# A change to a kernel

A Trainium2 kernel in raw Bass. Each change is traced through the code before it is run; then its result is given, and at the end why.

## The inputs

From the reference program:

~~~python
D_MODEL = 1024
BATCH = 1
SEQ = 1024
DEPTH = 2
CHUNK = 64
CONV_W = 4
EPS = 1e-6
F32 = jnp.float32
GDN_HEADS = 4
GDN_DK = 128
GDN_DV = 128
GDN_W = GDN_HEADS * GDN_DV
SSD_HEADS = 16
SSD_P = 64
SSD_N = 128
SSD_GROUPS = 2
SSD_W = SSD_HEADS * SSD_P
RET_HEADS = 4
RET_DK = 128
RET_DV = 128
RET_W = RET_HEADS * RET_DV
ROPE_BASE = 10000.0
MIX_W = GDN_W + SSD_W + RET_W
GDN_SIZES = [GDN_HEADS * GDN_DK, GDN_HEADS * GDN_DK, GDN_W, GDN_W, GDN_HEADS, GDN_HEADS]
SSD_SIZES = [SSD_W, SSD_GROUPS * SSD_N, SSD_GROUPS * SSD_N, SSD_W, SSD_HEADS]
RET_SIZES = [RET_HEADS * RET_DK, RET_HEADS * RET_DK, RET_W, RET_W]
IN_SIZES = GDN_SIZES + SSD_SIZES + RET_SIZES
N_IN = sum(IN_SIZES)
GDN_CONV_CH = 2 * GDN_HEADS * GDN_DK + GDN_W
SSD_CONV_CH = SSD_W + 2 * SSD_GROUPS * SSD_N
kernel_name = "hybrid_gdn_ssd_retention_parallel_groups"
_drawn_inputs = setup_inputs
def setup_inputs(seed: int = 0) -> dict:
    key = jax.random.key(seed)
    ks = jax.random.split(key, 16)
    nrm = jax.random.normal
    def inv_softplus_dt(k, shape):
        dt = jnp.exp(jax.random.uniform(k, shape, F32, np.log(1e-3), np.log(1e-1)))
        return dt + jnp.log(-jnp.expm1(-dt))
    return {
        "x": nrm(ks[0], (BATCH, SEQ, D_MODEL), F32),
        "pre_norm": 1.0 + 0.05 * nrm(ks[1], (DEPTH, D_MODEL), F32),
        "post_norm": 1.0 + 0.05 * nrm(ks[2], (DEPTH, D_MODEL), F32),
        "w_in": nrm(ks[3], (DEPTH, D_MODEL, N_IN), F32) * D_MODEL ** -0.5,
        "gdn_conv": nrm(ks[4], (DEPTH, CONV_W, GDN_CONV_CH), F32) * CONV_W ** -0.5,
        "gdn_A_log": jnp.log(jax.random.uniform(ks[5], (DEPTH, GDN_HEADS), F32, 1.0, 16.0)),
        "gdn_dt_bias": inv_softplus_dt(ks[6], (DEPTH, GDN_HEADS)),
        "gdn_norm": 1.0 + 0.05 * nrm(ks[7], (DEPTH, GDN_DV), F32),
        "ssd_conv": nrm(ks[8], (DEPTH, CONV_W, SSD_CONV_CH), F32) * CONV_W ** -0.5,
        "ssd_conv_b": 0.02 * nrm(ks[9], (DEPTH, SSD_CONV_CH), F32),
        "ssd_A_log": jnp.log(jax.random.uniform(ks[10], (DEPTH, SSD_HEADS), F32, 1.0, 16.0)),
        "ssd_dt_bias": inv_softplus_dt(ks[11], (DEPTH, SSD_HEADS)),
        "ssd_D": 1.0 + 0.1 * nrm(ks[12], (DEPTH, SSD_HEADS), F32),
        "ssd_norm": 1.0 + 0.05 * nrm(ks[13], (DEPTH, SSD_W), F32),
        "ret_norm": 1.0 + 0.05 * nrm(ks[14], (DEPTH, RET_DV), F32),
        "w_out": nrm(ks[15], (DEPTH, MIX_W, D_MODEL), F32) * MIX_W ** -0.5,
    }
def setup_inputs(seed=0):
    import zlib
    import numpy as np
    out = dict(_drawn_inputs(seed))
    spreads = {}
    factors = {'gdn_norm': 2.947, 'ret_norm': 3.054, 'ssd_conv_b': 3.076}
    for name, (base, spread) in spreads.items():
        noise = np.random.default_rng([zlib.crc32(name.encode()), seed]).standard_normal(out[name].shape)
        drawn = base * np.exp(spread * noise) if base else spread * noise
        out[name] = __import__('jax').numpy.asarray(drawn.astype(out[name].dtype))
    for name, factor in factors.items():
        out[name] = (out[name] * factor).astype(out[name].dtype)
    return out
~~~

## The kernel

This version passes the check below. Parts that the changes do not touch are left out, as marked.

~~~python
from contextlib import ExitStack
import numpy as np
import concourse.bass as bass
from concourse import mybir
ALU = mybir.AluOpType
ACT = mybir.ActivationFunctionType
F32 = mybir.dt.float32
F32R = mybir.dt.float32r
P = 128
D, SEQ, DEPTH = 1024, 1024, 2
HALF = 512
NT = HALF // P
KD = D // P
PARTS = DEPTH * SEQ // HALF
EPS = 1e-6
GH, SH, RH = 4, 16, 4
SG, SP = 2, 64
# ... lines 18 to 20 left out
NSM = GH + NDEC
LEVELS = 7
TAPS = 4
GROUPS = 4
PC = 256
N_GDN_PC, N_GZ, N_BC, N_SZ, N_SX, N_RET = 6, 2, 2, 2, 2, 8
PIECES = ([("gz", 0)] + [("gdn", i) for i in range(4)] + [("gz", 1)] + [("gdn", i) for i in range(4, N_GDN_PC)]
# ... lines 28 to 31 left out
W_RING = 2
Q = KD
SBUF = 224 * 1024 - 1
UNITS = D // PC
# ... lines 36 to 111 left out
def front_steps():
# ... lines 113 to 123 left out
    for p in range(PARTS):
        for i, piece in enumerate(PIECES):
            for half in range(2):
                last = p + 1 < PARTS and (i, half) == (len(PIECES) - 1, 1)
# ... lines 128 to 155 left out
def make_plan():
    mix = [s for p in range(PARTS) for s in mixing_steps(p)]
    front = front_steps()
    plan, at, outs, tail = [], {}, [], []
    clock = {"pe": 0, "act": 0, "dve": 0, "pool": 0, "port": 0, "dma": 0, "table": None}
    def run(engine, work, *after, shared=False):
        begin = max([clock[engine], clock["port"] if shared else 0] + [at.get(e, 0) for e in after])
        clock[engine] = begin + work
# ... lines 164 to 166 left out
    def act(work, *after, table=None):
        if table and table != clock["table"]:
            clock["table"] = table
            work += TABLE
        return run("act", work, *after)
    def dma(work, *after):
        return run("dma", work, *after) + 1700
    def load_piece(n, after=()):
        for half in range(2):
            at["w_in", n, half] = dma(MB if n // len(PIECES) % 2 else MB // 2, *after)
    def needs(step):
# ... lines 178 to 191 left out
        if k == "small_turn":
            return [("small", p)]
        if k == "small2":
            return [("small_turn", p)]
# ... lines 196 to 202 stand in the diff
            return [("small2", p)]
        if k == "gdn_p":
            return [("x", p, *r)]
# ... lines 206 to 213 left out
        if k == "gdn_fin1":
            return [("gdn_oo", p, r[0]), ("gate", p, AT["gz", r[0] // 2])]
        if k in ("gdn_fin2", "ret_fin2"):
            return [(k[:3] + "_squares", p, r[0])]
# ... lines 218 to 224 stand in the diff
            return [("silu", 24 * p + 19 + 4 * r[0])]
        if k == "ssd_l":
            return [("xt_ssd", p, *r)]
# ... lines 228 to 254 left out
    def play(step):
        k, p = step[:2]
        r = step[2:]
        after = needs(step)
        pe = lambda w: run("pe", w, *after, "banks")
        dve = lambda w, *e: run("dve", w, *e)
        both = lambda w, *e: run("dve", w, *e, shared=True)
        pool = lambda w, *e: run("pool", w, *e, shared=True)
        def mark(name, time):
            at[name] = time
        def put(name, time, engine, work):
            at["_"] = time
            at[name] = run(engine, work, "_")
        if k == "scale":
# ... lines 269 to 275 stand in the diff
        elif k == "split":
            n, j = len(PIECES) * p + r[0], r[1]
            mark(("w_hi", n, j), act(620, ("w_in", n, j // 2)))
# ... lines 279 to 330 left out
        elif k == "split_out":
            mark("n", act(1700, *after))
            mark(("unit", out_no(step)), both(1700, "n"))
            mark(("kept", out_no(step)), dma(MB, ("unit", out_no(step))))
        elif k == "out":
            mark("n", pe(UNIT))
# ... lines 337 to 344 stand in the diff
            mark(("et", p, r[0]), act(600, "n", table="exp"))
        elif k == "gdn_turn":
            mark("n", pe(12 * TURN))
# ... lines 348 to 364 left out
        elif k == "gdn_p":
# ... lines 366 to 370 left out
            if lv == LEVELS - 1:
                after = []
# ... lines 373 to 393 left out
        elif k == "gdn_fin1":
            mark("n", dve(650, *after))
            both(650, "n")
# ... lines 397 to 405 stand in the diff
                mark("n", act(560, "n"))
                mark(("mixT", p, r[0], t), dve(640, "n"))
        elif k == "bc_turn":
# ... lines 409 to 416 left out
        elif k == "ssd_l":
            mark("x", both(600, *after))
            pool(1050, "x")
# ... lines 420 to 426 stand in the diff
            mark("y", pe(8 * LINE))
            if NT * g + c + 2 < NT * SG:
                at["lg_in", p, (NT * g + c + 2) // NT, (c + 2) % NT] = dma(MB // 2, "y")
# ... lines 430 to 473 left out
        if t == 1:
            load_piece(0)
    clock["dma"] += MB
# ... lines 477 to 484 stand in the diff
        times = []
        for j, tag in enumerate(tags):
# ... lines 487 to 490 left out
    def emit(step):
# ... lines 492 to 500 left out
        if step[0] == "gdn_x0":
            at["emptied", ("gdn_turn", *step[1:], "v")] = clock["dve"] + 60
# ... lines 503 to 536 stand in the diff
        if k == "ret_turn" and r[0] == 0 and ("ssd_norm3", p, SG - 1) not in done:
            return False
        return need is None or need in done
# ... lines 540 to 542 left out
    while mix_at < len(mix) or front_at < len(front) or outs or turns or any(sides.values()):
# ... lines 544 to 553 left out
        step = mix[mix_at] if mix_at < len(mix) and known(mix[mix_at]) else None
        if step and due(step) <= now + NEAR:
            mix_at += 1
# ... lines 557 to 562 stand in the diff
        unit = outs[0] if outs and ("small", smalls) in done and (outs[0][2] or not outs[0][1] or ("final", outs[0][1] - 1, NT - 1) in done) and (outs[0][1] % 2 or ("split_out", *outs[0][1:4]) in done) else None
        if unit and unit[1:3] == (PARTS - 1, GROUPS - 2):
            if front_at < len(front) and not stuck and len(outs) <= KEEP or front_at == len(front) and step and wait < HOLD:
                unit = None
        if unit and due(unit) <= now + NEAR and (late or stuck or wait > OUT_WAIT and apart >= APART):
# ... lines 568 to 573 left out
        elif front_needs and front_needs[0] and front_needs[0][0] in ("split", "rescale"):
# ... lines 575 to 582 left out
def emptied_by_act(step, tag):
    k = step[0]
    return (k in ("small", "small2", "cum_turn", "x_turn") or k == "gdn_p" and tag != step
# ... lines 586 to 598 stand in the diff
def out_no(step):
    return (step[1] * GROUPS + step[2]) * UNITS + step[3]
def unit_split_no(u):
    return u - GROUPS * UNITS * ((u // (GROUPS * UNITS) + 1) // 2)
# ... lines 603 to 607 left out
    return sum(32 for m in range(n % W_RING, n + 1, W_RING) if m // len(PIECES) % 2 == 0)
# ... lines 609 to 627 left out
def frees(p, i, half):
    need = []
    n = slot_of(p, i, half)
    if n is not None and n >= SLOTS:
# ... lines 632 to 638 stand in the diff
def no_state(step):
    return step[1] % 2 == 0 and step[3] == 0
def bank_uses(step):
# ... lines 642 to 656 left out
    if k == "gdn_gram":
        return [("mix", (*step, j)) for j in range(2)]
# ... lines 659 to 665 stand in the diff
        return [("mix", (*step, c)) for c in range(NT)]
    if k == "ssd_y":
# ... lines 668 to 675 left out
def hybrid_kernel(nc, x, w_in, w_small, w_out, cons, rope, pars, rows, post_norm, out):
# ... lines 677 to 686 left out
    wo_split = nc.dram_tensor("wo_split", (GROUPS * UNITS, 2, P, 4 * PC), F32, kind="Internal").ap()
    cum_rows = nc.dram_tensor("cum_rows", (PARTS, NT * NDEC, P), F32, kind="Internal").ap()
    w_split = nc.dram_tensor("w_split", (len(PIECES), 2, P, KD * PC), F32, kind="Internal").ap()
    with ExitStack() as ctx:
        def sb(name, *shape, dtype=F32):
            return ctx.enter_context(nc.sbuf_tensor(name, [P, *shape], dtype))
        def sem(name):
# ... lines 694 to 705 stand in the diff
        nega = sb("nega", DEPTH, NDEC)
        rp = sb("rp", ROPE)
        hT_hi, hT_lo = sb("hT_hi", KD, HALF, dtype=F32R), sb("hT_lo", KD, HALF, dtype=F32R)
        w_hi = sb("w_hi", W_RING, KD * PC, dtype=F32R)
        raw = sb("raw", 2, 3 + HALF)
# ... lines 711 to 720 stand in the diff
        st_r = sb("st_r", RH, P)
        beta = sb("beta", NT, GH)
# ... lines 723 to 754 left out
        small = flat[:, 3072:3072 + NT * NSM].rearrange("p (t n) -> p t n", t=NT)
# ... lines 756 to 759 left out
        filled = [sem(f"filled{b}") for b in range(8)]
        emptied = [sem(f"emptied{b}") for b in range(8)]
        loaded = sem("consts_loaded")
        w_in_sem = [[sem(f"piece_loaded{i}_{j}") for j in range(2)] for i in range(W_RING)]
# ... lines 764 to 770 stand in the diff
        pars_in, rows_in, later = sem("pars_loaded"), sem("rows_loaded"), sem("later_consts_loaded")
        xf_in = sem("xf_loaded")
        cum_stored, et_in = sem("cum_rows_stored"), sem("gdn_rows_loaded")
        lg_in = [sem(f"ssd_rows_loaded{i}") for i in range(2)]
        x_stored = [sem(f"x_stored{t}") for t in range(NT)]
        rope_in, post_in = sem("rope_loaded"), sem("post_loaded")
        act_step, dve_step, pool_step = sem("act_step"), sem("dve_step"), sem("pool_step")
# ... lines 778 to 784 left out
        S = {n: sem(n) for n in names}
# ... lines 786 to 791 left out
        def bank(tag):
            return ps[:, bank_of[tag], :]
        def bank4(tag, n=NT):
            return bank(tag).rearrange("p (c n) -> p c n", c=n)
        def wait_filled(eng, tag):
            eng.wait_ge(filled[bank_of[tag]], use_of[tag] + 1)
        def wait_emptied(eng, tag):
            eng.wait_ge(emptied[bank_of[tag]], use_of[tag] + 1)
        def empty(ins, tag):
            ins.then_inc(emptied[bank_of[tag]], 1)
# ... lines 802 to 819 left out
        where = {s: i for i, s in enumerate(plan)}
        units, loads = [], []
        for s in plan:
            if s[0] == "split_small":
                units.append(("small", s[1]))
# ... lines 825 to 836 stand in the diff
            p, i = divmod(n, len(PIECES))
            release = ("proj", *divmod(n - W_RING, len(PIECES)), 1, Q - 1)
# ... lines 839 to 841 left out
        for n in range(PARTS * NT):
            p, t = divmod(n, NT)
            release = [where["norm", (n - 2) // NT, (n - 2) % NT]] if n >= NT else [-6 if n < 2 else -4]
            if p and t < 2:
                release.append(where["ssd_y", p - 1, SG - 1, NT - 1])
# ... lines 847 to 857 stand in the diff
            loads.append((where["gdn_decay", p, 0], p, ("rope", p)))
            loads.append((where["cum_turn", p], p, ("cum_store", p)))
# ... lines 860 to 870 left out
        def slot_wait(eng, n):
# ... lines 872 to 874 left out
            if r[0] == "gdn_gram":
                wait_filled(eng, (*r, 1))
                eng.wait_ge(S["gdn_kq"], GH * r[1] + r[2] + 1)
            elif r[0] == "x_turn":
# ... lines 879 to 886 stand in the diff
            return (x if p < 2 else x1)[r:r + P, :]
# ... lines 888 to 893 stand in the diff
        def _(sp):
            for _, n, key in loads:
                kind, p = key[:2]
                if kind == "later":
                    sp.dma_start(con[:, C_LEV:], cons[:, C_LEV:]).then_inc(later, 16)
                    for l in range(1, DEPTH):
                        sp.dma_start(par[:, l, :], pars[l]).then_inc(later, 16)
                elif kind == "x":
# ... lines 902 to 905 left out
                    if p >= 2:
                        sp.wait_ge(x_stored[key[2]], 16 * (p - 1))
                    sp.dma_start(x_tile(n), x_rows(p, key[2])).then_inc(x_in[n if n < 4 else n % 2], 16)
                elif kind == "rest" and p == PARTS - 1:
                    wait_filled(sp, ("ret_o", p, RH - 1, NT - 1))
                    sp.dma_start(x_last(key[2]), x_rows(p, key[2])).then_inc(last_in[key[2]], 16)
# ... lines 912 to 919 stand in the diff
                        sp.wait_ge(S["f_done"], NT * p)
                    sp.dma_start(post[:], post_norm[p // 2].partition_broadcast(P)).then_inc(post_in, 16)
                elif kind == "rope":
                    if p:
                        sp.wait_ge(S["ret_sum"], 2 * RH * p)
# ... lines 925 to 950 left out
                elif kind == "in":
                    if n >= W_RING:
                        wait_filled(sp, ("proj", *divmod(n - W_RING, len(PIECES)), 1))
                        sp.wait_ge(w_kept[n % W_RING], kept_done(n - W_RING))
                    for j in range(2):
                        cols = slice(j * KD * PC // 2, (j + 1) * KD * PC // 2)
                        if p % 2 == 0:
                            sp.dma_start(wr[:, n % W_RING, cols], w_in[p // 2, key[2]][:, cols]).then_inc(w_in_sem[n % W_RING][j], 16)
                        else:
                            sp.dma_start(w_hi[:, n % W_RING, cols].bitcast(F32), w_split[key[2], 0][:, cols]).then_inc(w_in_sem[n % W_RING][j], 16)
                            sp.dma_start(w_lo[:, n % W_RING, cols].bitcast(F32), w_split[key[2], 1][:, cols]).then_inc(w_in_sem[n % W_RING][j], 16)
                elif kind == "keep":
                    sp.wait_ge(S["w_lo_ready"], 4 * split_no(n) + 4)
                    sp.dma_start(w_split[key[2], 0], w_hi[:, n % W_RING, :].bitcast(F32)).then_inc(w_kept[n % W_RING], 16)
                    sp.dma_start(w_split[key[2], 1], w_lo[:, n % W_RING, :].bitcast(F32)).then_inc(w_kept[n % W_RING], 16)
# ... lines 966 to 980 stand in the diff
                    k = (GROUPS - 1) * UNITS + n
                    hi, lo = tail_parts(n)
                    sp.dma_start(hi.bitcast(F32), wo_split[k, 0]).then_inc(tail_in[n], 16)
                    sp.dma_start(lo.bitcast(F32), wo_split[k, 1]).then_inc(tail_in[n], 16)
                else:
# ... lines 986 to 989 left out
                    if kind == "small":
                        sp.dma_start(wo[:, n % 2, 0:KD * NSM], w_small[p // 2].rearrange("p k n -> p (k n)")).then_inc(wo_in[n % 2], 16)
                    elif p % 2 == 0:
                        sp.dma_start(wo[:, n % 2, :], w_out[p // 2, key[2], key[3]]).then_inc(wo_in[n % 2], 16)
                    else:
                        k = out_no(key) % (GROUPS * UNITS)
                        sp.dma_start(wo_parts[:, n % 2, :].bitcast(F32), wo_split[k, 1]).then_inc(wo_in[n % 2], 16)
# ... lines 997 to 1001 left out
        def wsm_parts(p):
            r, n = unit_no["small", p] % 2, KD * NSM
            both = wo_parts[:, r, n:3 * n].rearrange("p (k e n) -> p k e n", k=KD, e=2)
            return wo[:, r, 0:n].rearrange("p (k n) -> p k n", k=KD), both
        @block.tensor
        def _(pe):
            last_use = {}
            def opened(tag):
                if use_of[tag]:
                    pe.wait_ge(emptied[bank_of[tag]], use_of[tag])
                return bank(tag)
            def close(ins, tag):
                ins.then_inc(filled[bank_of[tag]], 1)
            def mm(o, a, b, start=True, stop=True):
                return nc.tensor.matmul(o, a, b, start=start, stop=stop)
            def turn(o, a):
                return nc.tensor.transpose(o, a, ident)
            pe.wait_ge(loaded, 16)
            for s in plan:
# ... lines 1021 to 1030 left out
                elif k == "small":
                    b = opened(s)
                    both = wsm_parts(p)[1]
# ... lines 1034 to 1054 left out
                elif k == "proj":
                    i_, half, q = s[2], s[3], s[4]
                    n = len(PIECES) * p + i_
                    hi = w_hi[:, n % W_RING, :].rearrange("p (k n) -> p k n", k=KD)
                    lo = w_lo[:, n % W_RING, :].rearrange("p (k n) -> p k n", k=KD)
# ... lines 1060 to 1068 left out
                    for kk in ((q,) if wide else (k0, k0 + 1)):
                        if half == 0 and kk % 2 == 0 and (wide or v == 0):
                            if p % 2 == 0:
                                pe.wait_ge(S["w_lo_ready"], 4 * split_no(n) + kk // 2 + 1)
                            elif kk % 4 == 0:
                                pe.wait_ge(w_in_sem[n % W_RING][kk // 4], loads_done(n))
# ... lines 1075 to 1083 left out
                elif k == "out":
                    G, u, tp = s[2:]
                    k_out = out_no(s)
                    if k_out >= TAIL:
                        hi, lo = tail_parts(u)
                        if tp == 0:
# ... lines 1090 to 1104 stand in the diff
                                pe.wait_ge(S["wo_lo_ready"], 4 * unit_split_no(k_out) + kk + 1)
                            m_hi, m_lo = (m[:, kk, t * P:(t + 1) * P] for m in (mixT_hi, mixT_lo))
                            mm(o, m_hi, hi[:, kk, :], kk == 0, False)
# ... lines 1108 to 1110 left out
                elif k == "cum_turn":
                    wait_emptied(pe, ("small2", p))
# ... lines 1113 to 1179 left out
                elif k == "gdn_o":
# ... lines 1181 to 1186 left out
                    wait_emptied(pe, ("gdn_v", p, h, c))
                    b = opened(s)[:, 0:P]
                    close(mm(b, kdc[:, c, :], vhat[:, c % 2, :]), s)
# ... lines 1190 to 1199 stand in the diff
                        tag = (*s, t)
                        b = opened(tag)
                        for j in range(4):
# ... lines 1203 to 1290 left out
        def _(dve):
# ... lines 1292 to 1296 left out
            tt, ts, stt = nc.vector.tensor_tensor, nc.vector.tensor_scalar, nc.vector.scalar_tensor_tensor
# ... lines 1298 to 1310 left out
            for s in plan:
# ... lines 1312 to 1529 left out
                elif k == "gdn_fin3":
# ... lines 1531 to 1536 left out
                    tt(g, g, over_cols(ss[:, 6:10]), ALU.mult).then_inc(S["o_mixed"], 1)
# ... lines 1538 to 1543 left out
                elif k == "ret_fin3":
# ... lines 1545 to 1548 left out
                    wait_emptied(dve, ("proj", p, AT["ret", 2 * h + 1], 1))
                    chain(tt(g, g, over_cols(rs[:, 12:16]), ALU.mult))
# ... lines 1551 to 1556 stand in the diff
                        wait_filled(dve, tag)
                        dve.wait_ge(S["mix_hi"], NT * (GROUPS * p + s[2]) + t + 1)
# ... lines 1559 to 1569 stand in the diff
                    wait_filled(dve, s)
                    o = acc[:, 2 * tp:2 * tp + 2, u * PC:(u + 1) * PC]
# ... lines 1572 to 1577 left out
                    else:
                        wait_emptied(dve, ("out", p, G - 1, u, tp))
# ... lines 1580 to 1584 left out
                elif k == "ssd_y":
                    g, c = s[2:]
                    m = NT * (SG * p + g) + c
                    G = 4 * p + 1 + g
# ... lines 1589 to 1663 left out
        def _(act):
# ... lines 1665 to 1680 left out
            for s in plan:
# ... lines 1682 to 1701 left out
                elif k == "small_turn":
                    act.wait_ge(S["sm_abs"], p + 1)
                    A(sm_t[:, 1, :], sm_t[:, 5, :], ACT.Exp, scale=-1.0).then_inc(S["sm_exp"], 1)
                    A(beta[:], small[:, :, 0:GH], ACT.Exp, scale=-1.0).then_inc(S["sm_beta_exp"], 1)
                elif k == "split":
                    n, j = len(PIECES) * p + s[2], s[3]
                    if j == 0:
                        act.wait_ge(w_in_sem[n % W_RING][0], loads_done(n))
                        if n >= W_RING:
                            wait_filled(act, ("proj", *divmod(n - W_RING, len(PIECES)), 1))
                    if j == 2:
# ... lines 1713 to 1718 stand in the diff
                        wait_filled(act, tag)
                        A(mixT_hi[:, :, t * P:(t + 1) * P], bank4(tag), ACT.Copy).then_inc(S["mix_hi"], 1)
                elif k == "split_out":
                    u = ("out", *s[1:])
# ... lines 1723 to 1737 stand in the diff
                    A(both[:, :, 0], w, ACT.Copy).then_inc(S["wsm_hi_ready"], 1)
                elif k == "small2":
# ... lines 1740 to 1744 left out
                    A(dec[:, 1].rearrange("p t n -> p (t n)"), bank(s)[:, n:2 * n], ACT.Copy).then_inc(S["cum_ready"], 1)
# ... lines 1746 to 1751 left out
                elif k == "proj" and s[4] == Q - 1:
# ... lines 1753 to 1759 left out
                    if mt:
# ... lines 1761 to 1763 left out
                        if m == 0 and p:
                            act.wait_ge(S["ret_sum"], 2 * RH * p)
# ... lines 1766 to 1777 left out
                        ins.then_inc(S["conv_begun"], 1)
                        silu_at = (n, dst)
# ... lines 1780 to 1792 stand in the diff
                        A(v[:, 2 * half:2 * half + 2, :], b[:, :, 0:P], ACT.Copy)
                        empty(A(gate[:, G % 2, 2 * half:2 * half + 2, h * P:(h + 1) * P], b[:, :, P:2 * P], ACT.Silu), tag)
# ... lines 1795 to 1801 left out
                elif k == "gdn_turn":
# ... lines 1803 to 1807 left out
                    A(junk[:, 1, :], bank(tag), ACT.Square).then_inc(S["gdn_k_squares"], 1)
# ... lines 1809 to 1860 left out
                elif k == "ssd_norm1":
                    n = SG * p + s[2]
                    G = 4 * p + 1 + s[2]
# ... lines 1864 to 1870 left out
                elif k == "ssd_norm3":
                    n = SG * p + s[2]
                    G = 4 * p + 1 + s[2]
# ... lines 1874 to 1899 left out
        def _(pool):
# ... lines 1901 to 1907 left out
            for s in plan:
# ... lines 1909 to 1975 left out
                elif k == "split":
                    n, j = len(PIECES) * p + s[2], s[3]
                    pool.wait_ge(S["w_hi_ready"], 4 * split_no(n) + j + 1)
                    at = (slice(None), n % W_RING, slice(j * 512, (j + 1) * 512))
                    tt(w_lo[at], wr[at], w_hi[at], ALU.subtract)\
                        .then_inc(S["w_lo_ready"], 1)
                elif k == "split_small":
                    pool.wait_ge(S["wsm_hi_ready"], p + 1)
                    w, both = wsm_parts(p)
                    tt(both[:, :, 1], w, both[:, :, 0], ALU.subtract).then_inc(S["wsm_lo_ready"], 1)
def kernel(**inputs):
# ... lines 1987 to 1989 left out
    w, wo = f["w_in"], f["w_out"]
    at = np.cumsum([0, 512, 512, 512, 512, 4, 4, 1024, 256, 256, 1024, 16, 512, 512, 512, 512])
# ... lines 1992 to 2028 left out
~~~

## The check

Each version is built for the chip and then run in the instruction-level simulator with its race detector on. The run must end, and the outputs must be finite and agree with the reference within bounds. A version can fail by a data race, a semaphore race, a deadlock, NaN or inf, wrong values, a read of memory that it has not written, or a refusal by the build. The simulator fills memory that was never written with NaN and refuses most reads of bytes that still belong to an earlier tile.

## Change 1, to the kernel above

~~~diff
--- before.py
+++ after.py
@@ -196,7 +196,7 @@
         if k == "out":
             return [("mixT", p, r[0], 2 * r[2] + 1), ("unit", out_no(step))]
         if k == "split_out":
-            return [("raw", out_no(step)), ("kept", out_no(step) - 1)]
+            return [("raw", out_no(step)), ("kept", out_no(step) - 2)]
         if k in ("gdn_decay", "gdn_turn"):
             return [("et_in", p) if k == "gdn_decay" else ("silu", 24 * p + 3 * r[0] + 2)]
         if k == "cum_turn":
@@ -218,7 +218,7 @@
         if k in ("gdn_fin3", "ret_fin3"):
             return [(k[:3] + "_rstd", p, r[0])]
         if k == "mix_turn":
-            return [("mixed", p, r[0])]
+            return [("mixed", p, *r)]
         if k == "bc_turn":
             return [("silu", 24 * p + 15)]
         if k == "x_turn":
@@ -269,7 +269,7 @@
             mark(("sq", p, r[0]), act(1250, ("x_in", p, r[0])))
             mark(("sr", p, r[0]), pool(750, ("sq", p, r[0])))
         elif k == "rescale":
-            mark(("normed", p, r[0]), act(1150, *after))
+            mark(("normed", p, r[0]), act(1150, *after) + NORM_WAIT)
         elif k == "norm":
             mark("n", pe(8 * TURN))
             mark(("hT", p, r[0]), dve(3400, "n"))
@@ -337,8 +337,10 @@
             if r[2] == NT // 2 - 1:
                 u = out_no(step)
                 at["raw", u + 2] = dma(MB // 2, "n", ("kept", u))
-                if (u + 1) // (GROUPS * UNITS) % 2 and u + 1 < TAIL:
-                    at["unit", u + 1] = dma(MB // 2, "n", ("kept", u))
+                if (u + 2) // (GROUPS * UNITS) % 2 and u + 2 < TAIL:
+                    at["unit", u + 2] = dma(MB // 2, "n", ("kept", u))
+                if r[:2] == (GROUPS - 1, UNITS - 1):
+                    at["xf", p, 0] = clock["pe"] + 5500 if p < PARTS - 1 else 0
             mark(("acc", p, r[2]) if r[0] == GROUPS - 1 and r[1] == UNITS - 1 else "n", dve(640, "n"))
         elif k == "gdn_decay":
             mark("n", dve(1040, *after))
@@ -397,9 +399,15 @@
             mark(("gdn_squares", p, r[0]), act(600, "n"))
         elif k in ("gdn_fin2", "ret_fin2"):
             mark("n", dve(1000, *after))
-            mark((k[:3] + "_rstd", p, r[0]), pool(1010, "n"))
+            mark((k[:3] + "_rstd", p, r[0]), pool(1010, "n") + GATE_WAIT)
         elif k == "gdn_fin3":
-            mark(("mixed", p, 0), both(850, *after))
+            mark(("mixed", p, 0, r[0]), both(850, *after) + GATE_WAIT)
+        elif k == "mix_turn" and r[0] == 0:
+            mark("n", pe(4 * TURN) + 100)
+            mark("n", act(560, "n"))
+            mark("n", dve(640, "n"))
+            for t in range(NT):
+                at["mixT", p, 0, t] = at["n"]
         elif k == "mix_turn":
             for t in range(NT):
                 mark("n", pe(4 * TURN) + 100)
@@ -420,7 +428,7 @@
         elif k == "ssd_exp":
             mark(("ssd_exp", p, *r), act(3460, *after, table="exp"))
         elif k == "ssd_mask":
-            mark(("ssd_lg", p, *r), both(1200, *after))
+            mark(("ssd_lg", p, *r), both(1200, *after) + TABLE_WAIT)
         elif k == "ssd_y":
             g, c = r
             mark("z", pe(4 * LINE))
@@ -477,8 +485,13 @@
     load_piece(1)
     done, smalls = {("small", -1)}, -1
     sides = {k: [] for k in ("ssd", "fin", "norm", "post", "scale", "split", "unit")}
-    sides["unit"].append(("split_out", 0, 0, 0))
-    turns = [("mix_turn", p, g) for p in range(PARTS) for g in range(GROUPS)]
+    sides["unit"] += [("split_out", 0, 0, u) for u in range(2)]
+    order = []
+    def ring_free():
+        u = order[-2] if len(order) > 1 else None
+        return u is None or (u if u[0] == "small" else (*u, NT // 2 - 1)) in done
+    turns = [s for p in range(PARTS) for g in range(GROUPS)
+             for s in ([("mix_turn", p, g, h) for h in range(GH)] if g == 0 else [("mix_turn", p, g)])]
     held = []
     def bank_due(step):
         tags = [tag for pool, tag in bank_uses(step) if pool == "mix"]
@@ -503,34 +516,42 @@
         if step[0] == "split_small":
             nonlocal smalls
             smalls = step[1]
+            order.append(("small", step[1]))
+        if step[0] == "split_out" or step[0] == "out" and step[1] % 2 and step[4] == 0 and out_no(step) < TAIL:
+            order.append(("out", *step[1:4]))
         for chain, s in side_steps(step):
             sides[chain].append(s)
         if step[0] == "out" and step[4] == NT // 2 - 1:
-            p, u = divmod(out_no(step) + 1, GROUPS * UNITS)
+            p, u = divmod(out_no(step) + 2, GROUPS * UNITS)
             if p % 2 == 0 and p < PARTS:
                 sides["unit"].append(("split_out", p, *divmod(u, UNITS)))
         if step[0] == "mix_turn":
             if step[1:3] == (PARTS - 1, GROUPS - 1):
                 outs.extend(("out", *step[1:3], u, tp) for tp in range(NT // 2) for u in range(UNITS))
-            else:
+            elif step[2] or step[3] == GH - 1:
                 outs.extend(("out", *step[1:3], u, tp) for u in range(UNITS) for tp in range(NT // 2))
     def known(step):
         k, p = step[:2]
         r = step[2:]
         need = {"gdn_turn": lambda: half_after(p, AT["gdn", (3 * r[0] + 2) // 2], (3 * r[0] + 2) % 2),
                 "gdn_decay": lambda: ("cum_turn", p),
-                "split_out": lambda: ("small2", p) if r == (0, 0) else None,
+                "split_out": lambda: ("small2", p) if r == (0, 0) else ("final", p - 1, NT - 1) if r == (0, 1) and p
+                else ("split_small", p + 1) if r == (GROUPS - 1, 1) else None,
                 "gdn_p": lambda: ("gdn_fin1", p, r[0] - 1) if r[1:] == (1, 0) and r[0] else None,
                 "gdn_fin1": lambda: ("proj", p, AT["gz", r[0] // 2], 1, Q - 1),
                 "bc_turn": lambda: half_after(p, AT["bc", N_BC - 1], 1),
                 "x_turn": lambda: half_after(p, AT["sx", r[0], N_SX - 1], 1),
                 "ssd_l": lambda: ("gdn_fin1", p, GH - 1),
                 "ssd_y": lambda: ("ssd_mask", p, *r),
-                "mix_turn": lambda: (("gdn_fin3", p, GH - 1), ("ssd_norm3", p, 0), ("ssd_norm3", p, 1), ("ret_fin3", p, RH - 1))[r[0]],
+                "mix_turn": lambda: (("gdn_fin3", p, r[-1]), ("ssd_norm3", p, 0), ("ssd_norm3", p, 1), ("ret_fin3", p, RH - 1))[r[0]],
                 "ret_turn": lambda: ("proj", p, AT["ret", 2 * r[0] + 1], 1, Q - 1),
                 "ret_o": lambda: ("ret_fin3", p, r[0] - 1) if r[0] and not r[1] else None}.get(k)
         need = need and need()
+        if k == "final" and p < PARTS - 1:
+            need = ("out", p, GROUPS - 1, UNITS - 1, NT // 2 - 1)
         if k == "ssd_y" and ("proj", p, AT["sz", r[0], N_SZ - 1], 1, Q - 1) not in done:
+            return False
+        if k == "split_out" and not (ring_free() and out_no(step) == sum(u[0] == "out" for u in order)):
             return False
         if k == "x_turn" and r[0] == 0 and ("gdn_fin1", p, GH - 1) not in done:
             return False
@@ -557,6 +578,8 @@
             emit(step)
             continue
         front_needs = [n for n in front[front_at][1] if n not in done] if front_at < len(front) else [None]
+        if front_at < len(front) and front[front_at][0][0] == "split_small" and not ring_free():
+            front_needs.append(("ring", ))
         wait = due(step) - now if step else OUT_WAIT + 1
         late = not front_needs and due(front[front_at][0]) > now + LATE
         stuck = any(n and n[0] not in ("split", "rescale") for n in front_needs) or front_at == len(front)
@@ -586,13 +609,16 @@
             or (k, tag[-1]) in (("gdn_turn", "q"), ("gdn_s", "q"), ("bc_turn", 0), ("ret_turn", "k")))
 def half_after(p, i, half):
     return ("proj", p, i + half, 1 - half, Q - 1)
-OUT_WAIT = 3500
-LATE = 300
+GATE_WAIT = 0
+TABLE_WAIT = 1500
+NORM_WAIT = 3000
+OUT_WAIT = 1500
+LATE = 1000
 SPLIT_FROM = 6
-APART = 8
+APART = 12
 KEEP = 4
 HOLD = 500
-NEAR = 40
+NEAR = 0
 FAR = 1e12
 SLICE, LINE, TURN, UNIT, TABLE, MB = 705, 224, 109, 24 * 119, 1283, 3200
 TAIL = (PARTS * GROUPS - 1) * UNITS
@@ -632,7 +658,7 @@
         need.append(slot_reader(n - SLOTS))
     g = gate_of(p, i)
     if g is not None and g >= 2:
-        need.append(("mix_turn", (g - 2) // 4, (g - 2) % 4))
+        need.append(("mix_turn", p, 0, 2 * PIECES[i][2] + 1) if g % 4 == 2 else ("mix_turn", (g - 2) // 4, (g - 2) % 4))
     if PIECES[i][0] == "bc" and p:
         need.append(("ssd_y", p - 1, SG - 1, NT - 1))
     return need
@@ -659,7 +685,7 @@
     if k == "gdn_o":
         return ([("o", ("gdn_oo", *step[1:3]))] if step[3] == 0 else []) + [("mix", step)]
     if k == "mix_turn":
-        return [("mix", (*step, t)) for t in range(NT)]
+        return [("mix", (*step, t)) for t in range(NT)] if step[2] else [("mix", step)]
     if k == "bc_turn":
         return [("mix", (*step, j)) for j in range(2)]
     if k == "x_turn":
@@ -694,12 +720,15 @@
             return ctx.enter_context(nc.semaphore(name))
         ps = ctx.enter_context(nc.psum_tensor("ps", [P, 8, 512], F32))
         at = -(-(SBUF - nc.sbuf_bytes_remaining) // 32) * 32
-        sb("weights", W_RING * KD * PC + 2 * 4 * PC)
+        sb("weights", W_RING * KD * PC + 2 * 4 * PC + D)
         wr = nc.alloc_sbuf_tensor_at("w_loaded", [P, W_RING, KD * PC], F32, offset=at)
         w_lo = nc.alloc_sbuf_tensor_at("w_low", [P, W_RING, KD * PC], F32R, offset=at)
         at += 4 * W_RING * KD * PC
         wo = nc.alloc_sbuf_tensor_at("wo_loaded", [P, 2, 4 * PC], F32, offset=at)
         wo_parts = nc.alloc_sbuf_tensor_at("wo_parts", [P, 2, 4 * PC], F32R, offset=at)
+        at += 4 * 2 * 4 * PC
+        xfin = nc.alloc_sbuf_tensor_at("xfin", [P, D], F32, offset=at)
+        wo_hi_odd = nc.alloc_sbuf_tensor_at("wo_hi_odd", [P, 4 * PC], F32R, offset=at)
         con = sb("con", C_END)
         par = sb("par", DEPTH, Q_END)
         row = sb("row", DEPTH, R_END)
@@ -711,10 +740,10 @@
         halo = sb("halo", 24, 3)
         slot = sb("slot", SLOTS, 4 * HALF)
         bc = sb("bc", 4, HALF)
-        xfin, post = sb("xfin", D), sb("post", D)
+        post = sb("post", D)
         gate = sb("gate", 2, NT, 512)
         mixT_hi, mixT_lo = sb("mixT_hi", 4, HALF, dtype=F32R), sb("mixT_lo", 4, HALF, dtype=F32R)
-        wo_hi = sb("wo_hi", 4 * PC, dtype=F32R)
+        wo_hi = [sb("wo_hi", 4 * PC, dtype=F32R), wo_hi_odd]
         acc = sb("acc", NT, D)
         st_g = sb("st_g", GH, P)
         st_s = sb("st_s", SG, 512)
@@ -764,7 +793,8 @@
         w_kept = [sem(f"piece_kept{i}") for i in range(W_RING)]
         wo_in = [sem(f"unit_loaded{i}") for i in range(2)]
         wo_kept = [sem(f"unit_kept{i}") for i in range(2)]
-        wo_hi_in, wo_hi_kept = sem("unit_high_loaded"), sem("unit_high_kept")
+        wo_hi_in = [sem(f"unit_high_loaded{b}") for b in range(2)]
+        wo_hi_kept = [sem(f"unit_high_kept{b}") for b in range(2)]
         tail_in = [sem(f"last_unit_loaded{i}") for i in range(UNITS)]
         x_in = [sem(f"x_loaded{i}") for i in range(4)]
         last_in = [sem(f"x_last_loaded{i}") for i in range(NT)]
@@ -825,12 +855,13 @@
             if s[0] == "split_out" or s[0] == "out" and s[1] % 2 and s[4] == 0 and out_no(s) < TAIL:
                 units.append(("out", *s[1:4]))
         unit_no = {u: i for i, u in enumerate(units)}
-        out_before = lambda u: ("out", (out_no(u) - 1) // (GROUPS * UNITS), *divmod((out_no(u) - 1) % (GROUPS * UNITS), UNITS))
+        out_before = lambda u: ("out", (out_no(u) - 2) // (GROUPS * UNITS), *divmod((out_no(u) - 2) % (GROUPS * UNITS), UNITS))
         unit_use = lambda u: u if u[0] == "small" else (*u, NT // 2 - 1)
         for n, u in enumerate(units):
             loads.append((where[unit_use(units[n - 2])] if n >= 2 else -3 if u[0] == "small" else -1, n, u))
             if u[0] == "out" and u[1] % 2:
-                loads.append((where[(*out_before(u), NT // 2 - 1)], n, ("high", *u[1:])))
+                after_final = where["final", u[1] - 1, NT - 1] if u[2:] == (0, 1) else -1
+                loads.append((max(where[(*out_before(u), NT // 2 - 1)], after_final), n, ("high", *u[1:])))
             elif u[0] == "out":
                 loads.append((where[(*u, 0)], n, ("keep_unit", *u[1:])))
         for n in range(PARTS * len(PIECES)):
@@ -847,11 +878,11 @@
             if p >= 2:
                 release.append(where["final", p - 2, t])
             loads.append((max(release), n, ("x", p, t)))
-            loads.append((where["ret_o", p, RH - 1, NT - 1] if p == PARTS - 1 else where["final", p, t - 1] if t else where["mix_turn", p, 2],
+            loads.append((where["ret_o", p, RH - 1, NT - 1] if p == PARTS - 1 else where["final", p, t - 1] if t else where["out", p, GROUPS - 1, UNITS - 1, NT // 2 - 1],
                           n, ("rest", p, t)))
             loads.append((where["final", p, t], -1, ("store", p, t)))
         for u in range(UNITS):
-            loads.append((max(where["proj", PARTS - 1, len(PIECES) - 1, 1, Q - 1], where["out", PARTS - 1, GROUPS - 2, UNITS - 1, 0]),
+            loads.append((max(where["proj", PARTS - 1, len(PIECES) - 1, 1, Q - 1], where["out", PARTS - 1, GROUPS - 2, UNITS - 3, NT // 2 - 1]),
                           u, ("tail", PARTS - 1, u)))
         for p in range(PARTS):
             loads.append((where["mix_turn", p, 2], p, ("post", p)))
@@ -879,8 +910,11 @@
                 wait_filled(eng, (*r, NT - 1))
             else:
                 wait_filled(eng, r)
-        def gate_wait(eng, G):
-            if G >= 2:
+        def gate_wait(eng, G, p, piece):
+            if G % 4 == 2:
+                for h in range(2 * piece[2], 2 * piece[2] + 2):
+                    wait_filled(eng, ("mix_turn", p, 0, h))
+            elif G >= 2:
                 wait_filled(eng, ("mix_turn", (G - 2) // 4, (G - 2) % 4, NT - 1))
         def x_rows(p, t):
             r = (p % 2) * HALF + t * P
@@ -888,6 +922,8 @@
         def tail_parts(u):
             at = (slice(None), u // 2, slice(u % 2 * 4 * PC, (u % 2 + 1) * 4 * PC))
             return w_hi[at], w_lo[at]
+        def hi_kept(k):
+            return 16 * (unit_split_no(k) // 2 + 1)
         def kept_units(n):
             return sum(units[m][0] == "out" and units[m][1] % 2 == 0 for m in range(n % 2, n + 1, 2))
         @block.sync
@@ -912,8 +948,11 @@
                 elif kind == "rest":
                     if key[2]:
                         sp.wait_ge(S["f_done"], n)
-                    elif p:
-                        sp.wait_ge(S["f_done"], n)
+                    else:
+                        last = ("out", p, GROUPS - 1, UNITS - 1)
+                        wait_filled(sp, (*last, NT // 2 - 1))
+                        if p % 2 == 0:
+                            sp.wait_ge(wo_hi_kept[1], hi_kept(out_no(last)))
                     sp.dma_start(xfin[:], x_rows(p, key[2])).then_inc(xf_in, 16)
                 elif kind == "post":
                     if p:
@@ -966,15 +1005,17 @@
                 elif kind == "keep_unit":
                     k = out_no(key)
                     sp.wait_ge(S["wo_lo_ready"], 4 * unit_split_no(k) + 4)
-                    sp.dma_start(wo_split[k % (GROUPS * UNITS), 0], wo_hi[:].bitcast(F32)).then_inc(wo_hi_kept, 16)
+                    sp.dma_start(wo_split[k % (GROUPS * UNITS), 0], wo_hi[k % 2][:].bitcast(F32)).then_inc(wo_hi_kept[k % 2], 16)
                     sp.dma_start(wo_split[k % (GROUPS * UNITS), 1], wo_parts[:, n % 2, :].bitcast(F32)).then_inc(wo_kept[n % 2], 16)
                 elif kind == "high":
                     k = out_no(key)
                     before = out_before(key)
                     wait_filled(sp, (*before, NT // 2 - 1))
                     if before[1] % 2 == 0:
-                        sp.wait_ge(wo_hi_kept, 16 * (unit_split_no(k - 1) + 1))
-                    sp.dma_start(wo_hi[:].bitcast(F32), wo_split[k % (GROUPS * UNITS), 0]).then_inc(wo_hi_in, 16)
+                        sp.wait_ge(wo_hi_kept[k % 2], hi_kept(k - 2))
+                    if key[2:] == (0, 1):
+                        sp.wait_ge(S["f_done"], NT * p)
+                    sp.dma_start(wo_hi[k % 2][:].bitcast(F32), wo_split[k % (GROUPS * UNITS), 0]).then_inc(wo_hi_in[k % 2], 16)
                 elif kind == "tail":
                     for v in range(W_RING):
                         wait_filled(sp, ("proj", PARTS - 1, len(PIECES) - 1 - v, 1))
@@ -1090,15 +1131,19 @@
                             pe.wait_ge(tail_in[u], 32)
                     else:
                         r = unit_no[s[:4]] % 2
-                        hi, lo = wo_hi[:], wo_parts[:, r, :]
+                        hi, lo = wo_hi[k_out % 2][:], wo_parts[:, r, :]
                         if tp == 0 and p % 2:
                             loaded_unit(pe, s[:4])
-                            pe.wait_ge(wo_hi_in, 16 * (k_out - GROUPS * UNITS * (p // 2 + 1) + 1))
+                            pe.wait_ge(wo_hi_in[k_out % 2], 16 * ((k_out - GROUPS * UNITS * (p // 2 + 1)) // 2 + 1))
                     hi, lo = (a.rearrange("p (k n) -> p k n", k=4) for a in (hi, lo))
                     b = opened(s)
                     for v in range(2):
                         t = 2 * tp + v
-                        wait_emptied(pe, ("mix_turn", p, G, t))
+                        if G:
+                            wait_emptied(pe, ("mix_turn", p, G, t))
+                        elif t == 0:
+                            for h in range(GH):
+                                wait_emptied(pe, ("mix_turn", p, 0, h))
                         o = b[:, v * PC:(v + 1) * PC]
                         for kk in range(4):
                             if p % 2 == 0 and tp == 0 and v == 0:
@@ -1190,10 +1235,17 @@
                     i = mm(bank(oo)[:, c * P:(c + 1) * P], att[:, c, :], vhat[:, c % 2, :])
                     if c == NT - 1:
                         close(i, oo)
+                elif k == "mix_turn" and s[2] == 0:
+                    h = s[3]
+                    pe.wait_ge(S["o_mixed"], 8 * p + h + 1)
+                    b = opened(s)
+                    for t in range(NT):
+                        i = turn(b[:, t * P:(t + 1) * P], gate[:, 4 * p % 2, t, h * P:(h + 1) * P])
+                    close(i, s)
                 elif k == "mix_turn":
                     G = 4 * p + s[2]
-                    if s[2] in (0, 3):
-                        pe.wait_ge(S["o_mixed"], 8 * p + (4 if s[2] == 0 else 8))
+                    if s[2] == 3:
+                        pe.wait_ge(S["o_mixed"], 8 * p + 8)
                     else:
                         pe.wait_ge(S["ssd_mixed"], SG * p + s[2])
                     for t in range(NT):
@@ -1551,6 +1603,11 @@
                     empty(tt(g, g, bank4(oo), ALU.mult), oo)
                     wait_emptied(dve, oo)
                     dve.sem_inc(S["o_mixed"], 1)
+                elif k == "mix_turn" and s[2] == 0:
+                    h = s[3]
+                    wait_filled(dve, s)
+                    dve.wait_ge(S["mix_hi"], NT * GROUPS * p + h + 1)
+                    empty(tt(mixT_lo[:, h, :], bank(s), mixT_hi[:, h, :], ALU.subtract), s)
                 elif k == "mix_turn":
                     for t in range(NT):
                         tag = (*s, t)
@@ -1559,11 +1616,12 @@
                         empty(tt(mixT_lo[:, :, t * P:(t + 1) * P], bank4(tag), mixT_hi[:, :, t * P:(t + 1) * P], ALU.subtract), tag)
                 elif k == "split_out":
                     r = unit_no["out", *s[1:]] % 2
+                    hi = wo_hi[out_no(s) % 2]
                     for kk in range(4):
                         dve.wait_ge(S["wo_hi_ready"], 4 * unit_split_no(out_no(s)) + kk + 1)
                         at = slice(kk * PC, (kk + 1) * PC)
                         q = Q_MIX + 4 * s[2] + kk
-                        stt(wo_parts[:, r, at], wo[:, r, at], par[:, l, q:q + 1], wo_hi[:, at], ALU.mult, ALU.subtract)\
+                        stt(wo_parts[:, r, at], wo[:, r, at], par[:, l, q:q + 1], hi[:, at], ALU.mult, ALU.subtract)\
                             .then_inc(S["wo_lo_ready"], 1)
                 elif k == "out":
                     G, u, tp = s[2:]
@@ -1713,6 +1771,9 @@
                         act.wait_ge(w_in_sem[n % W_RING][1], loads_done(n))
                     A(w_hi[:, n % W_RING, j * 512:(j + 1) * 512], wr[:, n % W_RING, j * 512:(j + 1) * 512], ACT.Copy)\
                         .then_inc(S["w_hi_ready"], 1)
+                elif k == "mix_turn" and s[2] == 0:
+                    wait_filled(act, s)
+                    A(mixT_hi[:, s[3], :], bank(s), ACT.Copy).then_inc(S["mix_hi"], 1)
                 elif k == "mix_turn":
                     for t in range(NT):
                         tag = (*s, t)
@@ -1723,15 +1784,17 @@
                     k_out = out_no(s)
                     r = unit_no[u] % 2
                     loaded_unit(act, u)
-                    if k_out:
+                    if k_out > 1:
                         before = out_before(u)
                         wait_filled(act, (*before, NT // 2 - 1))
                         if before[1] % 2 == 0:
-                            act.wait_ge(wo_hi_kept, 16 * (unit_split_no(k_out - 1) + 1))
+                            act.wait_ge(wo_hi_kept[k_out % 2], hi_kept(k_out - 2))
+                    if p and s[2:] == (0, 1):
+                        act.wait_ge(S["f_done"], NT * p)
                     for kk in range(4):
                         at = slice(kk * PC, (kk + 1) * PC)
                         q = Q_MIX + 4 * s[2] + kk
-                        A(wo_hi[:, at], wo[:, r, at], ACT.Copy, scale=par[:, l, q:q + 1]).then_inc(S["wo_hi_ready"], 1)
+                        A(wo_hi[k_out % 2][:, at], wo[:, r, at], ACT.Copy, scale=par[:, l, q:q + 1]).then_inc(S["wo_hi_ready"], 1)
                 elif k == "split_small":
                     loaded_unit(act, ("small", p))
                     w, both = wsm_parts(p)
@@ -1780,13 +1843,13 @@
                     elif kind in ("gz", "sz"):
                         j = PIECES[i][-1]
                         G = gate_of(p, i)
-                        gate_wait(act, G)
+                        gate_wait(act, G, p, PIECES[i])
                         empty(A(gate[:, G % 2, 2 * half:2 * half + 2, j * PC:(j + 1) * PC],
                                 bank(tag).rearrange("p (t n) -> p t n", t=2), ACT.Silu), tag)
                     elif PIECES[i][1] % 2:
                         h = PIECES[i][1] // 2
                         G = gate_of(p, i)
-                        gate_wait(act, G)
+                        gate_wait(act, G, p, PIECES[i])
                         b = bank(tag).rearrange("p (t n) -> p t n", t=2)
                         v = slot[:, (10 * p + 6 + h) % SLOTS, 1024:1536].rearrange("p (t n) -> p t n", t=NT)
                         slot_wait(act, 10 * p + 6 + h)
~~~

### Trace

1. The diff in order.
- Planner times, needs and constants: `kept` and `unit` marks move from one unit back to two, `mixed` becomes per head, and NEAR, APART, LATE and others change.
- `sides["unit"]` starts with two splits. `order` and `ring_free` model the two-slot `wo` ring. `turns` splits group 0 into four head steps.
- `known` gains conditions for `final` and `split_out`. `frees` and `gate_wait` become per head for G%4==2.
- `bank_uses` gives a group 0 turn one bank per head.
- `xfin` moves into the `weights` block, and `wo_hi_odd` aliases it. `wo_hi`, `wo_hi_in` and `wo_hi_kept` become pairs.
- Loads: the high load follows out k-2, and `rest` 0 and `tail` move.
- PE, DVE and ACT get a branch for `mix_turn` group 0. `split_out` and `out` index `wo_hi` by parity.

2. Space. `weights` grows by D = 1024 floats and the separate `xfin` of 1024 floats goes, so the net is zero. `at` advances by 4*2*4*256 = 8192 bytes past `wo`, which is exactly the size of `wo`. `xfin` and `wo_hi_odd` are 4096 bytes each and fit the added D floats. Two semaphores are added; the total is not printed, and nothing printed shows it reaching the 256 on the core, of which some are reserved.

3. Head turns. For p=0, h=0, PE waits `o_mixed` >= 1. `gdn_fin3` increments once per head and `ret_fin3` once per head, 8 per part, so h=3 waits 4 and p=3, h=3 waits 28. Four transposes of `gate[:, 0, t, h*P:...]` fill columns t*128 of one 512-column bank. Previously bank t held head j at column j*128 and was stored in `mixT[:, :, t*P:]`. Now the bank goes to `mixT[:, h, :]`, the same layout. GH = NT = 4, so `mix_hi` still rises by 4 in group 0, and group 1 of part 0 still waits for 5 at t=0. DVE waits for `mix_hi` before it reads the bank, so ACT and DVE do not meet in it.

4. Does `out` in group 0 see all of mixT? At t==0 it waits on the emptied counts of all four heads. tp=1 (t=2, 3) has no wait, but tp=0 of the same unit precedes it on PE. DVE empties after ACT's copy, so high and low parts are both covered.

5. Could a head turn overwrite mixT while group 3 of the previous part still reads it? ACT waits for the transposes' filled count. The Trainium skill's tensor engine page says matmuls start and complete in program order, so this covers earlier outs when the plan places the turn after them. The test that holds a turn until outs is empty is in lines left out. `turns` stays sequential, and group 0 appends its outs only after h=3, so no out falls between heads.

6. Gate reuse. For G=4p+2, piece j writes columns 256j..256j+255, which are heads 2j and 2j+1. `gate_wait` waits on exactly those two fills, and `frees` asks for head 2j+1, which the plan emits after 2j. For G%4==0, 1 and 3 the earlier turn is group 2, 3 or 1, whose tags still end in NT-1. No printed place still names the old three-element group 0 step.

7. Parity counts for keeps. Splits number 0..15 for k 0..15, and 16..31 for k 32..47. `hi_kept(14)` = 16*(7+1) = 128, the eighth even keep. `hi_kept(47)` = 16*(15+1) = 256, the sixteenth odd keep. The write for k waits on keep k-2, so two keeps on one semaphore are never both in flight.

8. Parity counts for high loads. k=16 and 17 each wait for 16 on their own semaphore; k=31 waits 16*(15//2+1) = 128; k=48 gives (48-32)//2+1 = 9, so 144. Load k+2 waits for out k to fill, and out k has already waited for load k, so neither count can be met by the wrong transfer.

9. WAR on `wo_hi[k%2]` in even parts. ACT for k waits for the fill of out k-2, tp=1. That PE unit waited on four `wo_lo_ready` counts, so DVE's read is over, and `wo_hi_kept` covers the DRAM store. For k=0 and 1 there is no earlier user, and `k_out > 1` skips both. For k=32 and 33 the predecessor belongs to part 1, which has no keep, so the fill alone suffices.

10. The alias. `rest` 0 of part 0 writes `xfin` while unit 15 owns the bytes: SP waits for the fill of (0,3,3) tp=1 and `wo_hi_kept[1]` >= 128. Part 1 has no keep, and the fill covers the last reader, 31. In the other direction, k=17 waits `f_done` >= 4 on SP, k=33 waits 8 on ACT, and k=49 waits 12 on SP. `rest` t=1..3 waits `f_done` n as before. The wait removed from `rest` 0 for p>0 is recovered, because the last fill follows unit (p,0,1), which waited on `f_done` NT*p. Part 3 loads `x_last` instead. A DMA completion is taken at its full 16 throughout, as the Trainium skill's DMA page requires.

11. Does SP's queue now close a cycle? Keep 15 is placed at out 15 tp=0 and `rest` 0 at tp=1, so the keep comes first. `final` needs out (p,3,3) tp=1. High 17 sits no earlier than final (0,3), after `rest` 3 at final (0,2). Outs of group 0 need the previous final, and `split_out` (p,0,1) does too. Everything SP waits for is planned no later than the load's place.

12. Can the planner stall? `split_small` p+1 needs order[-2] used. With order [11, 12], unit 11 is in group 2 and does not need the last retention pieces; split 13 is held until `split_small` is emitted. Then order is [12, small] and split 13 needs out 12, which needs `small` done and the group 3 turn emitted. Split 32 needs 32 outs counted, and out 31 is not blocked by it. Odd outs run in sequence, so their slot two back is used.

13. Tail loads move to (3,2,1) tp=1. They write `w_hi` and `w_lo` after the last proj fills, which the printed waits enforce, and `wo_hi` is not touched. Units 60..63 have no high load.

14. The riskiest new access is `wo_hi_odd` over `xfin`. It is closed by `act.wait_ge(S["f_done"], NT * p)`, the matching SP wait, and the fill plus `wo_hi_kept[1]` wait before `rest` 0. The remaining doubt is in omitted scheduler lines and buffer placements. The forecast is a pass.

Verdict before the run: it passes the check (chance of passing: 83 in 100).

### Result

The version passed the check. It also gave the right result on a Trainium2 chip.

## Why change 1 passed

A near version failed with a data race:

~~~text
RaceCondition: Single-core race (core 0)
WRITE(wo_hi_odd_54) without proper synchronization with prior op WRITE(post) that updates post_loaded to 16, but this WRITE only waited on post_loaded >= 0. The prior op is SDMA packets on HWDGE queue of SP (qSPDynamicHW) engines 0,1,2,3,4,5,6,7,8,9,10,11,12,13,14,15 (#142 on engine 0).
Prior Instruction I-309 :  SP DMACopy out=[dt.float32@post_set:[[1024, 128], [1, 1024]]] in=[dt.float32@in_post_set:[[0, 128], [1, 1024]]] queue=qSPDynamicHW mode=Copy oob_is_err=True cce_op=AluOpType.bypass single_packet=False ant_dge_precooked=True  update:S[post_loaded]+=16
[cut]
~~~

From that version to this one:

~~~diff
--- before.py
+++ after.py
@@ -721,5 +721,5 @@
         ps = ctx.enter_context(nc.psum_tensor("ps", [P, 8, 512], F32))
         at = -(-(SBUF - nc.sbuf_bytes_remaining) // 32) * 32
-        sb("weights", W_RING * KD * PC + 2 * 4 * PC)
+        sb("weights", W_RING * KD * PC + 2 * 4 * PC + D)
         wr = nc.alloc_sbuf_tensor_at("w_loaded", [P, W_RING, KD * PC], F32, offset=at)
         w_lo = nc.alloc_sbuf_tensor_at("w_low", [P, W_RING, KD * PC], F32R, offset=at)
@@ -727,4 +727,7 @@
         wo = nc.alloc_sbuf_tensor_at("wo_loaded", [P, 2, 4 * PC], F32, offset=at)
         wo_parts = nc.alloc_sbuf_tensor_at("wo_parts", [P, 2, 4 * PC], F32R, offset=at)
+        at += 4 * 2 * 4 * PC
+        xfin = nc.alloc_sbuf_tensor_at("xfin", [P, D], F32, offset=at)
+        wo_hi_odd = nc.alloc_sbuf_tensor_at("wo_hi_odd", [P, 4 * PC], F32R, offset=at)
         con = sb("con", C_END)
         par = sb("par", DEPTH, Q_END)
@@ -738,8 +741,4 @@
         slot = sb("slot", SLOTS, 4 * HALF)
         bc = sb("bc", 4, HALF)
-        at = -(-(SBUF - nc.sbuf_bytes_remaining) // 32) * 32
-        sb("residual_or_unit", D)
-        xfin = nc.alloc_sbuf_tensor_at("xfin", [P, D], F32, offset=at)
-        wo_hi_odd = nc.alloc_sbuf_tensor_at("wo_hi_odd", [P, 4 * PC], F32R, offset=at)
         post = sb("post", D)
         gate = sb("gate", 2, NT, 512)
~~~

The easiest place to break was the address of `wo_hi_odd`, which is placed by hand over `xfin`. Here both lie in bytes the block reserves. `at` is taken just before `sb("weights", W_RING * KD * PC + 2 * 4 * PC + D)`, which is (4096 + 2048 + 1024) * 4 = 28672 bytes. `w_loaded` takes 16384, `wo` takes 8192, and `at += 4 * 2 * 4 * PC` leaves exactly 4096 for `xfin` and `wo_hi_odd`.

The near version recomputed `at` from `nc.sbuf_bytes_remaining` after `bc`, behind several `alloc_sbuf_tensor_at` calls, and reserved `residual_or_unit` there. Its message pairs a write of `wo_hi_odd` with the DMA write of `post`, the tensor declared next. The two therefore shared bytes, and no wait on `post_loaded` joins them because the code treats them as separate. Likely the recomputed offset no longer matched where `sb` placed the block; how the counter behaves is not printed.

The rule comes from the message and the code: hand-placed tensors must lie in their reserved block, unless waits order them against every tensor whose bytes they share. The intended sharing with `xfin` is ordered by `act.wait_ge(S["f_done"], NT * p)` and its SP twin one way, and by the last fill plus `wo_hi_kept[1]` the other way.

The trace in hindsight. The forecast was right. Step 2 decided it: `at` moves 8192 bytes past `wo`, and the 4096-byte pair fits the added D floats. Step 10 then closes the intended alias, with 128 for `hi_kept(15)` and 4, 8 and 12 for `f_done`; these recount correctly. Step 14 ranked the semaphores of the alias as the riskiest point, while the near run broke on its address, which step 2 had covered.

Steps 5 and 12 rested partly on left-out scheduler lines, and step 2 on a semaphore total that is not printed. The result settles these for this build: a plan is found, the semaphores suffice, and the race detector finds no race. The chip run gave right values too.

To carry over. When a change moves a hand-placed alias, check that its offset matches where `sb` places the reserving block, and add the bytes of every tensor carved from it. An offset recomputed from the remaining-bytes counter after other hand placements needs its own check against the neighbouring tensor.
